# A change to a kernel

A Trainium2 kernel in Tile. Each change is traced through the code before it is run; then its result is given, and at the end why.

## The inputs

From the reference program:

~~~python
D_MODEL = 1024
BATCH = 1
SEQ = 256
DEPTH = 1
GRID_W = 64
CTX_LEN = 256
MLA_HEADS = 8
MLA_Q_RANK = 256
MLA_KV_RANK = 256
MLA_NOPE = 64
MLA_ROPE = 32
MLA_V = 64
MLA_SCALE = (MLA_NOPE + MLA_ROPE) ** -0.5
Q_BLOCK = 128
RET_HEADS = 4
RET_DK = 128
RET_DV = 128
RET_CHUNK = 128
D_FF = 2816
CONV_WIDTH = 3
ROPE_BASE = 10000.0
EPS = 1e-6
MLA_WIDTH = MLA_HEADS * MLA_V
RET_WIDTH = RET_HEADS * RET_DV
MIX_WIDTH = MLA_WIDTH + RET_WIDTH
IN_SIZES = (MLA_Q_RANK, MLA_KV_RANK, MLA_ROPE, RET_HEADS * RET_DK, RET_HEADS * RET_DK, RET_WIDTH, RET_WIDTH)
IN_SPLITS = tuple(int(v) for v in np.cumsum(IN_SIZES)[:-1])
IN_COLS = int(sum(IN_SIZES))
CHUNK = 64
D_MIX = D_MODEL
SWA_HEAD_DIM = 64
SWA_HEADS = (D_MIX // 2) // SWA_HEAD_DIM
SWA_KV_HEADS = 2
SWA_WIDTH = SWA_HEADS * SWA_HEAD_DIM
SWA_KV_WIDTH = SWA_KV_HEADS * SWA_HEAD_DIM
WINDOW = 128
WINDOW_CHUNKS = WINDOW // CHUNK
HGRN_HEAD_DIM = 128
HGRN_WIDTH = D_MIX - SWA_WIDTH
D_IN = sum(IN_SIZES_2)
MEM_LEN = 256
def setup_inputs(seed=0):
    out = dict(first_inputs(seed))
    for name, value in second_inputs(seed + 1).items():
        if name != "x":
            out[name + "_2"] = value
    return out
def setup_inputs(seed=0):
    import zlib
    import numpy as np
    out = dict(_drawn_inputs(seed))
    spreads = {}
    factors = {'g_norm1': 7.161,
     'g_q': 8.0,
     'g_kv': 8.0,
     'g_ret': 8.0,
     'g_norm2': 6.408,
     'conv_b': 6.005,
     'sinks_2': 64.0,
     'hgrn_lb_2': 5.966}
    for name, (base, spread) in spreads.items():
        noise = np.random.default_rng([zlib.crc32(name.encode()), seed]).standard_normal(out[name].shape)
        drawn = base * np.exp(spread * noise) if base else spread * noise
        out[name] = __import__('jax').numpy.asarray(drawn.astype(out[name].dtype))
    for name, factor in factors.items():
        out[name] = (out[name] * factor).astype(out[name].dtype)
    return out
~~~

## The kernel

This version passes the check below. Parts that the changes do not touch are left out, as marked.

~~~python
import math
from contextlib import ExitStack
import numpy as np
import concourse.bass as bass
import concourse.tile as tile
from concourse import mybir
F32 = mybir.dt.float32
F32R = mybir.dt.float32r
BF16 = mybir.dt.bfloat16
U32 = mybir.dt.uint32
AF = mybir.ActivationFunctionType
ALU = mybir.AluOpType
AX = mybir.AxisListType
PSUM = bass.MemoryType.PSUM
P = 128
T = 256
D = 1024
KD = D // P
FF = 2816
KF = FF // P
EPS = 1e-6
LAG = 6
FM_COLS = {}
# ... lines 24 to 29 left out
NFM = _o
ROW_COLS = {}
_o = 0
for _n, _w in (("g_ret", 512), ("onorm", 128), ("sinks", 8), ("ret_decay", 8), ("g_final", 1024),
               ("g_mix_post", 1024), ("g_x_post", 1024), ("g_ffn_post", 1024), ("b_ada", 6144)):
    ROW_COLS[_n] = (_o, _o + _w)
    _o += _w
NROW = _o
CST = {}
_o = 0
for _n, _w in (("ident", 128), ("mcos", 64), ("msin", 64), ("rcos", 128), ("rsin", 256), ("wexp", 4),
               ("rpos", 384), ("rneg", 384), ("ipos", 256)):
    CST[_n] = (_o, _o + _w)
    _o += _w
NCST1 = _o
NC1 = CST["rpos"][0]
CST2 = {}
_o = 0
for _n, _w in (("causal", 128), ("swa", 256)):
    CST2[_n] = (_o, _o + _w)
    _o += _w
NCST2 = _o
def body(tc, A, out):
    nc = tc.nc
    es = ExitStack()
    with es:
        _body(nc, tc, A, out, es)
def _body(nc, tc, A, out, es):
    pool = lambda name, bufs=1, **kw: es.enter_context(tc.tile_pool(name=name, bufs=bufs, **kw))
    cp = pool("cp")
    ps = pool("ps", space=PSUM)
    sm = pool("sm", bufs=6)
    per = pool("per")
    def acc_tile():
        return ps.tile([P, 512], F32, tag="acc", name="acc", bufs=4)
    def tr_tile():
        return ps.tile([P, 512], F32, tag="tr", name="tr", bufs=2)
    def at_tile():
        return ps.tile([P, 512], F32, tag="at", name="at", bufs=2)
    def small(w=1, tag="sm", bufs=None):
        kw = {} if bufs is None else {"bufs": bufs}
        return sm.tile([P, w], F32, tag=f"{tag}{w}", name=f"{tag}{w}", **kw)
    fm = cp.tile([P, NFM], F32, name="fm")
    nc.sync.dma_start(fm, A["fm"])
    FM = lambda n, i=None: (fm[:, FM_COLS[n][0]:FM_COLS[n][1]] if i is None
                            else fm[:, FM_COLS[n][0] + i:FM_COLS[n][0] + i + 1])
    def bc_row(dst, name, a=0, b=None):
        o, e = ROW_COLS[name]
        e = e if b is None else o + b
        o = o + a
        nc.sync.dma_start(dst, A["rows"][0:1, o:e].broadcast_to([P, e - o]))
    mhalf = cp.tile([P, 8], F32, name="mhalf")
    nc.vector.memset(mhalf, -0.5)
    ones = cp.tile([P, P], F32, name="ones")
    nc.vector.memset(ones, 1.0)
    ident = cp.tile([P, P], F32, name="ident")
    nc.sync.dma_start(ident, A["cst1"][:, 0:128])
    junk = cp.tile([P, 512], BF16, name="junk")
    def finish_rstd(ss, n, w=1, mul=None):
        r = small(w, "rs")
        nc.gpsimd.tensor_scalar(out=r, in0=ss, scalar1=1.0 / n, scalar2=EPS, op0=ALU.mult, op1=ALU.add)
        nc.gpsimd.tensor_tensor(out=r, in0=r, in1=mhalf[:, 0:w], op=ALU.pow)
        return r
    def rms(parts, n):
        parts = [p[:, i:min(i + 512, p.shape[-1])] for p in parts for i in range(0, p.shape[-1], 512)]
        ss = small(len(parts), "ss")
        for i, a in enumerate(parts):
            w = a.shape[-1]
            nc.scalar.activation(junk[:, 0:w], a, AF.Square, accum_out=ss[:, i:i + 1])
        if len(parts) > 1:
            s1 = small(1, "ss")
            nc.vector.tensor_tensor(out=s1, in0=ss[:, 0:1], in1=ss[:, 1:2], op=ALU.add)
            ss = s1
        return finish_rstd(ss, n)
    def split_from(h, l, src):
        nc.scalar.copy(h, src)
        nc.vector.tensor_tensor(out=l, in0=src, in1=h.bitcast(F32), op=ALU.subtract)
    def transpose_split(src, dh, dl, nblk):
        for b in range(0, nblk, 4):
            m = min(4, nblk - b)
            t = tr_tile()
            for j in range(m):
                nc.tensor.transpose(t[:, j * P:(j + 1) * P], src[:, (b + j) * P:(b + j + 1) * P], ident)
            tv = t[:, 0:m * P].rearrange("p (j n) -> p j n", j=m)
            split_from(dh[:, b:b + m, :], dl[:, b:b + m, :], tv)
    class Xt:
        def __init__(self, pl, tag, nk, n, bufs):
            self.h = pl.tile([P, nk, n], F32R, tag=tag + "h", name=tag + "h", bufs=bufs)
            self.l = pl.tile([P, nk, n], F32R, tag=tag + "l", name=tag + "l", bufs=bufs)
        def half(self, t):
            return self.h[:, :, t * P:(t + 1) * P], self.l[:, :, t * P:(t + 1) * P]
    def mm3(accs, xh, xl, wh, wl, first, last):
        for i, a in enumerate(accs):
            nc.tensor.matmul(a, lhsT=xh, rhs=wh[i], start=first, stop=False)
        for i, a in enumerate(accs):
            nc.tensor.matmul(a, lhsT=xh, rhs=wl[i], start=False, stop=False)
        for i, a in enumerate(accs):
            nc.tensor.matmul(a, lhsT=xl, rhs=wh[i], start=False, stop=last)
    class Weights:
        def __init__(self, pl, nraw, nsplit):
            self.base, self.nraw, self.nsplit = pl, nraw, nsplit
            self.ext, self.next, self.n = None, 0, 0
        def extend(self, pl, nsplit):
            self.ext, self.next, self.n = pl, nsplit, 0
        def raw(self):
            return self.base.tile([P, 1024], F32, tag="raw", name="raw", bufs=self.nraw)
        def pair(self):
            n = self.n
            self.n += 1
            late = self.ext is not None and (n // self.next) % 2
            pl, tag, bufs = (self.ext, "x", self.next) if late else (self.base, "w", self.nsplit)
            return [pl.tile([P, 1024], F32R, tag=tag + c, name=tag + c, bufs=bufs) for c in "hl"]
        def unit(self, ap, nk, width, gains=None):
# ... lines 143 to 145 left out
            if nk == 1:
                nc.sync.dma_start(raw[:, 0:n], ap)
            else:
                nc.sync.dma_start(raw[:, 0:n].rearrange("p (k n) -> p k n", k=nk),
                                  ap.rearrange("(k p) n -> p k n", p=P))
            if gains is None:
                nc.scalar.copy(wh[:, 0:n], raw[:, 0:n])
                nc.vector.tensor_tensor(out=wl[:, 0:n], in0=raw[:, 0:n], in1=wh[:, 0:n].bitcast(F32),
                                        op=ALU.subtract)
            else:
                for k in range(nk):
                    s = slice(k * width, (k + 1) * width)
                    nc.scalar.activation(wh[:, s], raw[:, s], AF.Copy, scale=gains[k])
                    nc.vector.scalar_tensor_tensor(out=wl[:, s], in0=raw[:, s], scalar=gains[k],
                                                   in1=wh[:, s].bitcast(F32), op0=ALU.mult,
                                                   op1=ALU.subtract)
            return wh, wl
    class Unit:
        def __init__(self, W, ap, ks, width, gain=None):
            self.W, self.ap, self.ks, self.width, self.gain = W, ap, ks, width, gain
            self.t = None
        def get(self):
            if self.t is None:
                g = None if self.gain is None else [FM(self.gain, k) for k in self.ks]
                self.t = self.W().unit(self.ap, len(self.ks), self.width, g)
            return self.t
    def units_for(W, w, c0, width, K, gain=None):
        nk = max(1, min(K, 1024 // width))
        res = []
        for k in range(0, K, nk):
            res.append(Unit(W, w[k * P:(k + nk) * P, c0:c0 + width], list(range(k, k + nk)), width, gain))
        return res
    def gemm_unit(accs, xs, u, K):
        wh, wl = u.get()
        for j, k in enumerate(u.ks):
            o = j * u.width
            step = u.width if u.width <= 512 else 512
            whs = [wh[:, o + i:o + i + step] for i in range(0, u.width, step)]
            wls = [wl[:, o + i:o + i + step] for i in range(0, u.width, step)]
            mm3(accs, xs[0][:, k, :], xs[1][:, k, :], whs, wls, k == 0, k == K - 1)
    xr = [per.tile([P, D], F32, name=f"xr{t}") for t in range(2)]
    KV = lambda shape, dt=F32: per.tile(list(shape), dt, tag="kv", name="kv", bufs=4)
    kTm = [KV((P, 4, T)) for _ in range(2)]
    vm = [KV((P, D)) for _ in range(2)]
    A2 = per.tile([P, 8], F32, name="A2")
    B2 = per.tile([P, 8], F32, name="B2")
    XT = lambda: Xt(per, "xT", 8, T, 2)
    bct = lambda: per.tile([P, D], F32, tag="bc", name="bc", bufs=2)
    WP = Weights(pool("wp"), 4, 4)
    W = lambda: WP
    silc = cp.tile([P, 8, 2], F32, name="silc")
    nc.scalar.activation(silc.rearrange("p k s -> p s k"), fm[:, 0:16].rearrange("p (s k) -> p s k", s=2), AF.Silu)
    with ExitStack() as e1:
        p1 = lambda name, bufs=1: e1.enter_context(tc.tile_pool(name=name, bufs=bufs))
        s = p1("s1")
        S8 = lambda shape=(P, 8, T), dt=F32: s.tile(list(shape), dt, tag="s8", name="s8", bufs=4)
        S4 = lambda shape=(P, 1024), dt=F32: s.tile(list(shape), dt, tag="s4", name="s4", bufs=9)
        S2 = lambda shape=(P, 512), dt=F32: s.tile(list(shape), dt, tag="s2", name="s2", bufs=5)
        S1 = lambda shape=(P, 256), dt=F32: s.tile(list(shape), dt, tag="s1k", name="s1k", bufs=4)
        c1 = s.tile([P, NC1 - 128], F32, name="c1")
        C1 = lambda n: c1[:, CST[n][0] - 128:CST[n][1] - 128]
        memr = []
        for t in range(2):
            m = S4()
            nc.sync.dma_start(m, A["mem"][t * P:(t + 1) * P, :])
            memr.append(m)
        memT_h = S8(dt=F32R)
        memT_l = S8(dt=F32R)
        for t in range(2):
            r = rms([memr[t]], D)
            mn = S4()
            nc.scalar.activation(mn, memr[t], AF.Copy, scale=r)
            transpose_split(mn, memT_h[:, :, t * P:(t + 1) * P], memT_l[:, :, t * P:(t + 1) * P], 8)
        def ada_acc(g, eng=None):
            a = S4()
            nc.gpsimd.memset(a, 0.0)
            o = ROW_COLS["b_ada"][0] + g * 1024
            nc.sync.dma_start(a[0:1, :], A["rows"][0:1, o:o + 1024])
            return a
        def ada_unit(g, k, accs):
            raw = W().raw()
            nc.sync.dma_start(raw, A["w_ada"][k * P:(k + 1) * P, g * 1024:(g + 1) * 1024])
            for a, off in accs:
                nc.vector.scalar_tensor_tensor(out=a, in0=raw, scalar=silc[:, k, off:off + 1], in1=a,
                                               op0=ALU.mult, op1=ALU.add)
        def ada_fm(acc, dst):
            for b in range(0, 8, 4):
                t = tr_tile()
                for j in range(4):
                    nc.tensor.transpose(t[:, j * P:(j + 1) * P], acc[:, (b + j) * P:(b + j + 1) * P], ident)
                nc.vector.tensor_reduce(out=dst[:, b:b + 4], in_=t.rearrange("p (j n) -> p j n", j=4),
                                        axis=AX.X, op=ALU.add)
        def ada_bc(acc, dst):
            for i in range(2):
                t = tr_tile()
                nc.tensor.matmul(t, lhsT=ones, rhs=acc[:, i * 512:(i + 1) * 512], start=True, stop=True)
                nc.scalar.copy(dst[:, i * 512:(i + 1) * 512], t)
        def scale_gain(dst, sc, gname):
            nc.vector.scalar_tensor_tensor(out=dst, in0=sc, scalar=1.0, in1=FM(gname), op0=ALU.add, op1=ALU.mult)
        acc0 = [ada_acc(0), ada_acc(0)]
        mem_steps = []
        for g in range(2):
            st = {}
            def k_step(u, i, g=g, st=st):
                if i == 0:
                    st["acc"] = [acc_tile(), acc_tile()]
                wh, wl = u.get()
                for j, k in enumerate(u.ks):
                    for wt, xt, fl in ((wh, memT_h, 0), (wh, memT_l, 1), (wl, memT_h, 2)):
                        for b in range(4):
                            nc.tensor.matmul(st["acc"][b // 2][:, (b % 2) * T:(b % 2 + 1) * T],
                                             lhsT=wt[:, j * 512 + b * P:j * 512 + (b + 1) * P],
                                             rhs=xt[:, k, :], start=k == 0 and fl == 0 and b % 2 == 0,
                                             stop=k == 7 and fl == 2, skip_group_check=True)
                if i == 3:
                    for b in range(2):
                        nc.scalar.copy(kTm[g][:, b * 2:b * 2 + 2, :],
                                       st["acc"][b].rearrange("p (j n) -> p j n", j=2))
            for i, u in enumerate(units_for(W, A["wk_x"], g * 512, 512, 8, "g_mem")):
                mem_steps.append(lambda u=u, i=i, f=k_step: f(u, i))
        for g in range(2):
            st = {}
            def v_step(u, i, g=g, st=st):
                if i == 0:
                    st["acc"] = [acc_tile(), acc_tile()]
                for t in range(2):
                    sl = slice(t * P, (t + 1) * P)
                    gemm_unit([st["acc"][t]], (memT_h[:, :, sl], memT_l[:, :, sl]), u, 8)
                    if i == 3:
                        nc.scalar.copy(vm[t][:, g * 512:(g + 1) * 512], st["acc"][t])
            for i, u in enumerate(units_for(W, A["wv_x"], g * 512, 512, 8, "g_mem")):
                mem_steps.append(lambda u=u, i=i, f=v_step: f(u, i))
        xnT = S8()
        cnT = S8()
        def norm_T(src, dst, t):
            r = rms([src], D)
            n = S4()
            nc.scalar.activation(n, src, AF.Copy, scale=r)
            for b in range(0, 8, 4):
                tt = tr_tile()
                for j in range(4):
                    nc.tensor.transpose(tt[:, j * P:(j + 1) * P], n[:, (b + j) * P:(b + j + 1) * P], ident)
                nc.scalar.copy(dst[:, b:b + 4, t * P:(t + 1) * P], tt.rearrange("p (j n) -> p j n", j=4))
        sc_ps = [at_tile() for _ in range(2)]
        def ada_pe(k):
            raw = W().raw()
            nc.sync.dma_start(raw, A["w_ada"][k * P:(k + 1) * P, 1024:2048])
            for i in range(2):
                nc.tensor.matmul(sc_ps[i][0:2, :], lhsT=silc[:, k, :], rhs=raw[:, i * 512:(i + 1) * 512],
                                 start=k == 0, stop=k == 7)
        n_mem = 0
        for i in range(16):
            if i == 3:
                for t in range(2):
                    nc.sync.dma_start(xr[t], A["x"][t * P:(t + 1) * P, :])
            if i == 6:
                ctxr = []
                for t in range(2):
                    m = S4()
                    nc.sync.dma_start(m, A["ctx"][t * P:(t + 1) * P, :])
                    ctxr.append(m)
            if i == 8:
                nc.sync.dma_start(c1, A["cst1"][:, 128:NC1])
            if i % 2 == 1:
                ada_unit(0, i // 2, [(acc0[0], 0), (acc0[1], 1)])
            else:
                ada_pe(i // 2)
            if i % 3 != 2 and n_mem < 10:
                mem_steps[n_mem]()
                n_mem += 1
            if i == 6:
                for t in range(2):
                    norm_T(xr[t], xnT, t)
            if i == 9:
                for t in range(2):
                    norm_T(ctxr[t], cnT, t)
        scr = S4((2, 1024))
        for i in range(2):
            nc.scalar.copy(scr[:, i * 512:(i + 1) * 512], sc_ps[i][0:2, :])
        sct = tr_tile()
        for k in range(8):
            nc.tensor.transpose(sct[:, 2 * k:2 * k + 2], scr[:, k * P:(k + 1) * P], ident[0:2, 0:2])
        sc1 = small(16, "sc1", 1)
        for i in range(2):
            nc.vector.tensor_tensor(out=sc1[:, i * 8:i * 8 + 8], in0=sct[:, 0:16].rearrange("p (k s) -> p k s", s=2)[:, :, i],
                                    in1=FM("b_sc1"), op=ALU.add)
        def mod_split(xnT, acc_sh, sc, nm):
            sh = small(8, "mod" + nm, 1)
            ada_fm(acc_sh, sh)
            scale_gain(sc, sc, "g_norm1")
            X = XT()
            for k in range(8):
                nc.vector.tensor_scalar(out=xnT[:, k, :], in0=xnT[:, k, :], scalar1=sc[:, k:k + 1],
                                        scalar2=sh[:, k:k + 1], op0=ALU.mult, op1=ALU.add)
                if k % 4 == 3:
                    q = slice(k - 3, k + 1)
                    split_from(X.h[:, q, :], X.l[:, q, :], xnT[:, q, :])
            return X
        hx = mod_split(xnT, acc0[0], sc1[:, 0:8], "x")
        mem_steps[10]()
        mem_steps[11]()
        hc = mod_split(cnT, acc0[1], sc1[:, 8:16], "c")
        rdec = cp.tile([P, 8], F32, name="rdec")
        bc_row(rdec, "ret_decay")
        lg = cp.tile([P, 8], F32, name="lg")
        nc.scalar.activation(lg, rdec, AF.Exp)
        nc.vector.tensor_scalar(out=lg, in0=lg, scalar1=-1.0, scalar2=None, op0=ALU.mult)
        wst = cp.tile([P, 2, 2, 4], F32, name="wst")
        for d in range(2):
            for jc in range(2):
                nc.vector.tensor_scalar(out=wst[:, d, jc, :], in0=lg[:, d * 4:d * 4 + 4],
                                        scalar1=C1("wexp")[:, d * 2 + jc:d * 2 + jc + 1], scalar2=None, op0=ALU.mult)
        nc.scalar.activation(wst, wst, AF.Exp)
        rqT = S4((P, 4, T))
        rkT = S4((P, 4, T))
        vx = S4((P, 2, 512))
        vc = S4((P, 2, 512))
        kcf = S4((P, 2, 512))
        kcb = S4((P, 2, 512))
        ada_queue = [(g, k) for g in (2, 4, 3) for k in range(8)]
        ada_cur = {}
        gt1 = bct()
        def ada_tick(n=1):
            for _ in range(n):
                if not ada_queue:
                    return
                g, k = ada_queue.pop(0)
                if k == 0:
                    ada_cur[g] = ada_acc(g)
                ada_unit(g, k, [(ada_cur[g], 0)])
                if k == 7:
                    a = ada_cur[g]
                    if g == 2:
                        ada_bc(a, gt1)
                    elif g == 3:
                        ada_fm(a, B2)
                    else:
                        ada_fm(a, A2)
                        scale_gain(A2, A2, "g_norm2")
        def proj(c0, width, toks, ticks=(1, 0)):
            us = units_for(W, A["w_in"], c0, width, 8)
            accs = [[acc_tile()] for _ in toks]
            for i, u in enumerate(us):
                for a, xs in zip(accs, toks):
                    gemm_unit([a[0][:, 0:width]], xs, u, 8)
                ada_tick(ticks[i % 2])
            return [a[0] for a in accs]
        TX = [hx.half(0), hx.half(1)]
        TC = [hc.half(0), hc.half(1)]
        def ret_rope(acc, t, dstT):
            t1 = S2()
            t2 = S2()
            av = acc.rearrange("p (h s n) -> p h s n", h=4, s=2)
            t1v = t1.rearrange("p (h s n) -> p (h s) n", h=4, s=2)
            t2v = t2.rearrange("p (h s n) -> p h s n", h=4, s=2)
            cosb = C1("rcos")[:, t * 64:(t + 1) * 64].unsqueeze(1).broadcast_to([P, 8, 64])
            nc.vector.tensor_tensor(out=t1v, in0=acc.rearrange("p (h n) -> p h n", h=8), in1=cosb, op=ALU.mult)
            for sd in range(2):
                sn = C1("rsin")[:, t * 128 + sd * 64:t * 128 + (sd + 1) * 64].unsqueeze(1).broadcast_to([P, 4, 64])
                nc.vector.tensor_tensor(out=t2v[:, :, sd, :], in0=av[:, :, 1 - sd, :], in1=sn, op=ALU.mult)
            nc.vector.tensor_tensor(out=t1, in0=t1, in1=t2, op=ALU.add)
            tt = tr_tile()
            for h in range(4):
                nc.tensor.transpose(tt[:, h * P:(h + 1) * P], t1[:, h * P:(h + 1) * P], ident)
            nc.scalar.copy(dstT[:, :, t * P:(t + 1) * P], tt.rearrange("p (h n) -> p h n", h=4))
        for i in range(12, 16):
            mem_steps[i]()
        accs = proj(544, 512, TX)
        for t in range(2):
            ret_rope(accs[t], t, rqT)
# ... lines 416 to 419 left out
        for u in us:
            wh, wl = u.get()
            k = u.ks[0]
            for t in range(2):
                xh, xl = TX[t][0][:, k, :], TX[t][1][:, k, :]
                mm3([aq[t][:, 0:256], akv[t][:, 0:288]], xh, xl, [wh[:, 0:256], wh[:, 256:544]],
                    [wl[:, 0:256], wl[:, 256:544]], k == 0, k == 7)
# ... lines 427 to 435 left out
        kpe = s.tile([P, 4, 32], F32, name="kpe")
        for t in range(2):
# ... lines 438 to 445 left out
            transpose_split(cq, cqT_h[:, :, t * P:(t + 1) * P], cqT_l[:, :, t * P:(t + 1) * P], 2)
        def rope32(dst, src, t, nh):
            cb = C1("mcos")[:, t * 32:(t + 1) * 32]
            sb = C1("msin")[:, t * 32:(t + 1) * 32]
            t1 = S1((P, nh, 32))
            t2 = S1((P, nh, 2, 2, 8))
            nc.vector.tensor_tensor(out=t1, in0=src, in1=cb.unsqueeze(1).broadcast_to([P, nh, 32]), op=ALU.mult)
            sv = src.rearrange("p h (r s e) -> p h r s e", r=2, s=2)
            sn = sb.rearrange("p (r s e) -> p r s e", r=2, s=2)
            for sd in range(2):
                nc.vector.tensor_tensor(out=t2[:, :, :, sd, :], in0=sv[:, :, :, 1 - sd, :],
                                        in1=sn[:, :, sd, :].unsqueeze(1).broadcast_to([P, nh, 2, 8]), op=ALU.mult)
            nc.vector.tensor_tensor(out=dst, in0=t1, in1=t2.rearrange("p h r s e -> p h (r s e)"), op=ALU.add)
# ... lines 459 to 520 left out
        SC = 96.0 ** -0.5
        def mla_half(t):
            o = acc_tile()
            sums = small(8, "sums")
            for h in range(8):
                sc = at_tile()
                nc.tensor.matmul(sc, lhsT=qTa[0:96, h, t * P:(t + 1) * P], rhs=kTa[h // 4][0:96, h % 4, :],
                                 start=True, stop=True)
                mx = small(1, "mx")
                nc.vector.tensor_reduce(out=mx, in_=sc, axis=AX.X, op=ALU.max)
                nc.vector.tensor_scalar(out=mx, in0=mx, scalar1=-SC, scalar2=None, op0=ALU.mult)
                pr = S2()
                nc.scalar.activation(pr, sc, AF.Exp, scale=SC, bias=mx, accum_out=sums[:, h:h + 1])
                tt = tr_tile()
                for j in range(4):
                    nc.tensor.transpose(tt[:, j * P:(j + 1) * P], pr[:, j * P:(j + 1) * P], ident)
                pT = S2()
                if h % 2:
                    nc.scalar.copy(pT, tt)
                else:
                    nc.vector.tensor_copy(pT, tt)
                for j in range(4):
# ... lines 543 to 550 left out
        mla_half(0)
        accs = proj(1056, 512, TX + TC, (2, 1))
        for t in range(2):
            ret_rope(accs[t], t, rkT)
        for t in range(2):
            for d, dst in ((0, kcf), (1, kcb)):
                nc.vector.tensor_tensor(out=dst[:, t, :].rearrange("p (h e) -> p h e", h=4),
                                        in0=accs[2 + t].rearrange("p (h e) -> p h e", h=4),
                                        in1=wst[:, d, t, :].unsqueeze(2).broadcast_to([P, 4, P]), op=ALU.mult)
        accs = proj(1568, 512, TX + TC, (2, 1))
        for t in range(2):
            nc.scalar.copy(vx[:, t, :], accs[t])
        for t in range(2):
            nc.scalar.copy(vc[:, t, :], accs[2 + t])
        mla_half(1)
        KS = 128.0 ** -0.5
        yn = S4((P, 2, 512))
        cr = S4()
        nc.sync.dma_start(cr, A["cst1"][:, NC1:NCST1])
        ipos = cr[:, 768:1024]
        ineg = S1()
        nc.vector.tensor_scalar(out=ineg, in0=ipos, scalar1=-1.0, scalar2=float(T + 1), op0=ALU.mult, op1=ALU.add)
        for h in range(4):
            hs = slice(h * P, (h + 1) * P)
            st = at_tile()
            for d, kc_ in ((0, kcf), (1, kcb)):
                for jc in range(2):
                    nc.tensor.matmul(st[:, d * P:(d + 1) * P], lhsT=kc_[:, jc, hs], rhs=vc[:, jc, hs],
                                     start=jc == 0, stop=jc == 1)
            sts = S1()
            nc.scalar.copy(sts, st[:, 0:256])
            qf = S1()
            qb = S1()
            nc.scalar.activation(qf, ipos, AF.Exp, scale=lg[:, h:h + 1])
            nc.scalar.activation(qb, ineg, AF.Exp, scale=lg[:, 4 + h:5 + h])
            nc.vector.tensor_tensor(out=qf, in0=qf, in1=rqT[:, h, :], op=ALU.mult)
            nc.vector.tensor_tensor(out=qb, in0=qb, in1=rqT[:, h, :], op=ALU.mult)
            ds_ = S2((P, 384))
            nc.vector.tensor_scalar(out=ds_, in0=cr[:, 384:768], scalar1=lg[:, 4 + h:5 + h], scalar2=None, op0=ALU.mult)
            nc.vector.scalar_tensor_tensor(out=ds_, in0=cr[:, 0:384], scalar=lg[:, h:h + 1], in1=ds_,
                                           op0=ALU.mult, op1=ALU.add)
            nc.scalar.activation(ds_, ds_, AF.Exp)
            at = at_tile()
            for jc in range(2):
                nc.tensor.matmul(at[:, jc * T:(jc + 1) * T], lhsT=rkT[:, h, jc * P:(jc + 1) * P], rhs=rqT[:, h, :],
                                 start=True, stop=True)
            aw = S2((P, 2, T))
            for jc in range(2):
                o = 128 - 128 * jc
                nc.vector.tensor_tensor(out=aw[:, jc, :], in0=at[:, jc * T:(jc + 1) * T],
# ... lines 601 to 604 left out
            for t in range(2):
                ts_ = slice(t * P, (t + 1) * P)
                y = yp[:, ts_]
                nc.tensor.matmul(y, lhsT=aw[:, 0, ts_], rhs=vx[:, 0, hs], start=True, stop=False)
                nc.tensor.matmul(y, lhsT=aw[:, 1, ts_], rhs=vx[:, 1, hs], start=False, stop=False)
                nc.tensor.matmul(y, lhsT=qf[:, ts_], rhs=sts[:, 0:P], start=False, stop=False)
                nc.tensor.matmul(y, lhsT=qb[:, ts_], rhs=sts[:, P:2 * P], start=False, stop=True)
            for t in range(2):
                nc.vector.bn_stats(out=bn[:, t * 6:t * 6 + 6], in_=yp[:, t * P:(t + 1) * P])
                nc.vector.bn_aggr(out=mv[:, t * 2:t * 2 + 2], in_=bn[:, t * 6:t * 6 + 6])
            rs = small(2, "grs", 2)
            nc.gpsimd.tensor_scalar(out=rs, in0=mv.rearrange("p (h s) -> p h s", s=2)[:, :, 1], scalar1=KS * KS,
                                    scalar2=EPS, op0=ALU.mult, op1=ALU.add)
            nc.gpsimd.tensor_tensor(out=rs, in0=rs, in1=mhalf[:, 0:2], op=ALU.pow)
            nc.gpsimd.tensor_scalar(out=rs, in0=rs, scalar1=KS, scalar2=None, op0=ALU.mult)
            for t in range(2):
                nc.vector.tensor_scalar(out=yn[:, t, hs], in0=yp[:, t * P:(t + 1) * P], scalar1=mv[:, 2 * t:2 * t + 1],
                                        scalar2=rs[:, t:t + 1], op0=ALU.subtract, op1=ALU.mult)
        gret = S2()
        bc_row(gret, "g_ret")
        accs = proj(2080, 512, TX, (0, 0))
        for t in range(2):
            gate = S2()
            nc.scalar.activation(gate, accs[t], AF.Silu)
            nc.vector.tensor_tensor(out=gate, in0=gate, in1=gret, op=ALU.mult)
            nc.vector.tensor_tensor(out=yn[:, t, :], in0=yn[:, t, :], in1=gate, op=ALU.mult)
            transpose_split(yn[:, t, :], oX.h[:, 4:8, t * P:(t + 1) * P], oX.l[:, 4:8, t * P:(t + 1) * P], 4)
        ada_tick(100)
    WP.extend(pool("wx"), 4)
    s2 = pool("s2")
    G4 = lambda shape=(P, 1024), dt=F32: s2.tile(list(shape), dt, tag="g4", name="g4", bufs=11)
    S2 = lambda shape=(P, 512), dt=F32: s2.tile(list(shape), dt, tag="t2", name="t2", bufs=3)
    c2 = s2.tile([P, NCST2], F32, name="c2")
    nc.sync.dma_start(c2, A["cst2"])
    C2 = lambda n: c2[:, CST2[n][0]:CST2[n][1]]
    shared = {}
    def once(name, f):
        if name not in shared:
            shared[name] = f()
        return shared[name]
    def drive(gens, lag):
        g0, g1 = gens
        n = 0
        live0 = live1 = True
        while live0 or live1:
            if live0:
                live0 = next(g0, "end") != "end"
            n += 1
            if live1 and (n > lag or not live0):
                live1 = next(g1, "end") != "end"
    def gemm(units, xs, K, nacc, width=512):
        accs = [acc_tile() for _ in range(nacc)]
        for u in units:
            gemm_unit([a[:, 0:width] for a in accs], xs, u, K)
            yield
        return accs
# ... lines 661 to 663 left out
    def seg1(t):
        accs = yield from gemm(wout_units, oX.half(t), 8, 2)
        for i in range(2):
            c = slice(i * 512, (i + 1) * 512)
            tmp = S2()
            nc.vector.tensor_tensor(out=tmp, in0=accs[i], in1=gt1[:, c], op=ALU.mult)
            nc.vector.tensor_tensor(out=xr[t][:, c], in0=xr[t][:, c], in1=tmp, op=ALU.add)
        r = rms([xr[t]], D)
        xn = G4()
        nc.scalar.activation(xn, xr[t], AF.Copy, scale=r)
        for b in range(0, 8, 4):
            tt = tr_tile()
            for j in range(4):
                nc.tensor.transpose(tt[:, j * P:(j + 1) * P], xn[:, (b + j) * P:(b + j + 1) * P], ident)
            hf = S2()
            for j in range(4):
                nc.vector.tensor_scalar(out=hf[:, j * P:(j + 1) * P], in0=tt[:, j * P:(j + 1) * P],
                                        scalar1=A2[:, b + j:b + j + 1], scalar2=B2[:, b + j:b + j + 1],
                                        op0=ALU.mult, op1=ALU.add)
            sl = (slice(None), slice(b, b + 4), slice(t * P, (t + 1) * P))
            split_from(h2.h[sl], h2.l[sl], hf.rearrange("p (j n) -> p j n", j=4))
        yield
        for part in range(2):
            a, = yield from gemm(up0_units[part], h2.half(t), 8, 1)
            u0 = once(f"u0{part}", lambda: G4((P, 2, 512)))
            nc.scalar.copy(u0[:, t, :], a)
    drive([seg1(0), seg1(1)], LAG)
    gt2 = bct()
    def conv_block(acc, f, dst):
        nc.scalar.activation(dst, acc, AF.Identity, scale=FM("conv1", f), bias=FM("conv_b", f))
        nc.vector.scalar_tensor_tensor(out=dst[:, 1:T], in0=acc[:, 0:T - 1], scalar=FM("conv0", f),
                                       in1=dst[:, 1:T], op0=ALU.mult, op1=ALU.add)
        nc.vector.scalar_tensor_tensor(out=dst[:, 0:T - 1], in0=acc[:, 1:T], scalar=FM("conv2", f),
                                       in1=dst[:, 0:T - 1], op0=ALU.mult, op1=ALU.add)
    def ffn_up(g):
        width = 512 if g < 5 else 256
        nb = width // P
        ya = G4((P, 4, T))
        yg = G4((P, 4, T))
        for part, dst in ((0, ya), (1, yg)):
            accs = [(tr_tile if part == 0 else at_tile)() for _ in range(nb // 2)]
            if g == 0:
                for b in range(nb):
                    for t in range(2):
                        nc.tensor.transpose(accs[b // 2][:, (b % 2) * T + t * P:(b % 2) * T + (t + 1) * P],
                                            shared[f"u0{part}"][:, t, b * P:(b + 1) * P], ident)
            for u in units_for(W, A["w_up"], part * FF + g * 512, width, 8) if g else ():
                wh, wl = u.get()
                for j, k in enumerate(u.ks):
                    for wt, xt, fl in ((wh, h2.h, 0), (wh, h2.l, 1), (wl, h2.h, 2)):
                        for b in range(nb):
                            nc.tensor.matmul(accs[b // 2][:, (b % 2) * T:(b % 2 + 1) * T],
                                             lhsT=wt[:, j * width + b * P:j * width + (b + 1) * P],
                                             rhs=xt[:, k, :], start=k == 0 and fl == 0 and b % 2 == 0,
                                             stop=k == 7 and fl == 2, skip_group_check=True)
            for b in range(nb):
                conv_block(accs[b // 2][:, (b % 2) * T:(b % 2 + 1) * T], part * KF + g * 4 + b, dst[:, b, :])
        nc.scalar.activation(yg[:, 0:nb, :], yg[:, 0:nb, :], AF.Silu)
        nc.vector.tensor_tensor(out=ya[:, 0:nb, :], in0=ya[:, 0:nb, :], in1=yg[:, 0:nb, :], op=ALU.mult)
        hh = G4((P, 4, T), F32R)
        hl = G4((P, 4, T), F32R)
        split_from(hh[:, 0:nb, :], hl[:, 0:nb, :], ya[:, 0:nb, :])
        return hh, hl
    def ffn_down(u, t, hT, accs):
        k = u.ks[0]
        hh, hl = hT[k // 4]
        sl = slice(t * P, (t + 1) * P)
        wh, wl = u.get()
        mm3(accs, hh[:, k % 4, sl], hl[:, k % 4, sl], [wh[:, 0:512], wh[:, 512:1024]],
            [wl[:, 0:512], wl[:, 512:1024]], k == 0, k == KF - 1)
    acc5 = [None]
    def ada5(k):
        if k == 0:
            acc5[0] = G4()
            nc.gpsimd.memset(acc5[0], 0.0)
            o = ROW_COLS["b_ada"][0] + 5 * 1024
            nc.sync.dma_start(acc5[0][0:1, :], A["rows"][0:1, o:o + 1024])
        raw = W().raw()
        nc.sync.dma_start(raw, A["w_ada"][k * P:(k + 1) * P, 5 * 1024:6 * 1024])
        nc.vector.scalar_tensor_tensor(out=acc5[0], in0=raw, scalar=silc[:, k, 0:1], in1=acc5[0],
                                       op0=ALU.mult, op1=ALU.add)
        if k == 7:
            for i in range(2):
                t = tr_tile()
                nc.tensor.matmul(t, lhsT=ones, rhs=acc5[0][:, i * 512:(i + 1) * 512], start=True, stop=True)
                nc.scalar.copy(gt2[:, i * 512:(i + 1) * 512], t)
    wdown_units = units_for(W, A["w_down"], 0, 1024, KF)
    hT1 = []
    dacc = [[acc_tile(), acc_tile()] for _ in range(2)]
    for g in range(6):
        hT1.append(ffn_up(g))
        if 1 <= g < 5:
            for u in wdown_units[4 * g - 4:4 * g]:
                for t in range(2):
                    ffn_down(u, t, hT1, dacc[t])
            if g < 3:
                for k in range(4 * g - 4, 4 * g):
                    ada5(k)
    ones_w2 = {
        "w_in": [units_for(W, A["w_in_2"], c0, w, 8, "g_mix_pre")
                 for c0, w in ((0, 512), (512, 256), (768, 512), (1280, 512), (1792, 512), (2304, 512))],
        "w_out": units_for(W, A["w_out_2"], 0, 1024, 8),
        "wq": units_for(W, A["wq_x"], 0, 1024, 8, "g_x_pre"),
        "wo": units_for(W, A["wo_x"], 0, 1024, 8),
        "gate": [units_for(W, A["w_gate"], g * 512, 512 if g < 5 else 256, 8, "g_ffn_pre") for g in range(6)],
        "up": [units_for(W, A["w_up2"], g * 512, 512 if g < 5 else 256, 8, "g_ffn_pre") for g in range(6)],
        "down": units_for(W, A["w_down2"], 0, 1024, KF),
    }
    bcs = {}
    def bc_once(name):
        if name not in bcs:
            bcs[name] = bct()
            bc_row(bcs[name], name)
        return bcs[name]
    onb = s2.tile([P, P], F32, name="onb")
    bc_row(onb, "onorm")
    snk = s2.tile([P, 8], F32, name="snk")
    bc_row(snk, "sinks")
    lbd = cp.tile([P, 8], F32, name="lbd")
    l0, l1 = FM("lb0"), FM("lb1")
    lmx = cp.tile([P, 4], F32, name="lmx")
    nc.vector.tensor_tensor(out=lmx, in0=l0, in1=l1, op=ALU.max)
    nc.vector.tensor_tensor(out=lbd[:, 0:4], in0=l0, in1=lmx, op=ALU.subtract)
    nc.vector.tensor_tensor(out=lbd[:, 4:8], in0=l1, in1=lmx, op=ALU.subtract)
    nc.scalar.activation(lbd, lbd, AF.Exp)
    nc.vector.tensor_tensor(out=lmx, in0=lbd[:, 0:4], in1=lbd[:, 4:8], op=ALU.add)
    nc.vector.reciprocal(lmx, lmx)
    lb = cp.tile([P, 4], F32, name="lb")
    lbm = cp.tile([P, 4], F32, name="lbm")
    nc.vector.tensor_tensor(out=lb, in0=lbd[:, 0:4], in1=lmx, op=ALU.mult)
    nc.vector.tensor_scalar(out=lbm, in0=lb, scalar1=-1.0, scalar2=1.0, op0=ALU.mult, op1=ALU.add)
    ATs = s2.tile([P, 512], F32, name="ATs")
    nc.gpsimd.memset(ATs, 0.0)
    def pair():
        g4 = G4()
        return g4[:, 0:512], g4[:, 512:1024]
    def post_norm(t, accs, gname):
        r = rms(accs, D)
        g = bc_once(gname)
        for i in range(2):
            c = slice(i * 512, (i + 1) * 512)
            tmp = S2()
            nc.vector.scalar_tensor_tensor(out=tmp, in0=accs[i], scalar=r, in1=g[:, c], op0=ALU.mult, op1=ALU.mult)
            nc.vector.tensor_tensor(out=xr[t][:, c], in0=xr[t][:, c], in1=tmp, op=ALU.add)
    def state():
        a, b = G4(), G4()
        return ([a[:, 0:512], a[:, 512:1024], b[:, 0:512]], b[:, 512:768],
                b[:, 768:1024].rearrange("p (c n) -> p c n", c=2))
# ... lines 812 to 841 left out
        nc.scalar.activation(ks, d1, AF.Exp, scale=-1.0)
# ... lines 843 to 855 left out
        at = at_tile()
# ... lines 857 to 903 left out
    def hgrn3(t, yh, gh):
        ts_ = slice(t * P, (t + 1) * P)
        nc.vector.tensor_tensor(out=yh, in0=yh, in1=gh, op=ALU.mult)
        yX = once("yX", XT)
        transpose_split(yh, yX.h[:, 4:8, ts_], yX.l[:, 4:8, ts_], 4)
# ... lines 909 to 1018 left out
        accs = dacc[t]
# ... lines 1020 to 1059 left out
        accs = yield from gemm(ones_w2["w_out"], shared["yX"].half(t), 8, 2)
# ... lines 1061 to 1065 left out
        accs = yield from gemm(ones_w2["wq"], u2.half(t), 8, 2)
        yield from xattn(t, accs, r)
        accs = yield from gemm(ones_w2["wo"], shared["oxX"].half(t), 8, 2)
# ... lines 1069 to 1088 left out
        accs = [acc_tile() for _ in range(2)]
# ... lines 1090 to 1099 left out
    def ang(p, dim):
        inv = (f(10000.0) ** (-np.arange(0, dim, 2, dtype=f) / f(dim))).astype(f)
        return (p.astype(f)[:, None] * inv[None, :]).astype(f)
# ... lines 1103 to 1135 left out
    rows = {"g_ret": g("g_ret"), "onorm": g("hgrn_onorm_2"), "sinks": g("sinks_2"),
            "ret_decay": g("ret_decay"), "g_final": g("g_final"), "g_mix_post": g("g_mix_post_2"),
            "g_x_post": g("g_x_post_2"), "g_ffn_post": g("g_ffn_post_2"), "b_ada": g("b_ada")}
# ... lines 1139 to 1153 left out
def kernel(**inputs):
# ... lines 1155 to 1159 left out
    for name, a in _layout(inputs).items():
        arrays[f"in_{name}_dram"] = a
        aps[name] = nc.dram_tensor(f"in_{name}_dram", a.shape, mybir.dt.from_np(a.dtype), kind="ExternalInput").ap()
    out = nc.dram_tensor("out_0_dram", (T, D), F32, kind="ExternalOutput").ap()
# ... lines 1164 to 1168 left out
~~~

## The check

Each version is built for the chip and then run in the instruction-level simulator with its race detector on. The run must end, and the outputs must be finite and agree with the reference within bounds. A version can fail by a data race, a semaphore race, a deadlock, NaN or inf, wrong values, a read of memory that it has not written, or a refusal by the build. The simulator fills memory that was never written with NaN and refuses most reads of bytes that still belong to an earlier tile. Tile gives a tile its slot at its first write; tiles of one tag take their slots in the order in which the code first writes them, while other ready work may be reordered; a deadlock over slots is found when the kernel is built.

## Change 1, to the kernel above

~~~diff
--- before.py
+++ after.py
@@ -58,7 +58,7 @@
     pool = lambda name, bufs=1, **kw: es.enter_context(tc.tile_pool(name=name, bufs=bufs, **kw))
     cp = pool("cp")
     ps = pool("ps", space=PSUM)
-    sm = pool("sm", bufs=6)
+    sm = pool("sm", bufs=3)
     per = pool("per")
     def acc_tile():
         return ps.tile([P, 512], F32, tag="acc", name="acc", bufs=4)
@@ -191,7 +191,7 @@
     B2 = per.tile([P, 8], F32, name="B2")
     XT = lambda: Xt(per, "xT", 8, T, 2)
     bct = lambda: per.tile([P, D], F32, tag="bc", name="bc", bufs=2)
-    WP = Weights(pool("wp"), 4, 4)
+    WP = Weights(pool("wp"), 5, 4)
     W = lambda: WP
     silc = cp.tile([P, 8, 2], F32, name="silc")
     nc.scalar.activation(silc.rearrange("p k s -> p s k"), fm[:, 0:16].rearrange("p (s k) -> p s k", s=2), AF.Silu)
@@ -201,7 +201,7 @@
         S8 = lambda shape=(P, 8, T), dt=F32: s.tile(list(shape), dt, tag="s8", name="s8", bufs=4)
         S4 = lambda shape=(P, 1024), dt=F32: s.tile(list(shape), dt, tag="s4", name="s4", bufs=9)
         S2 = lambda shape=(P, 512), dt=F32: s.tile(list(shape), dt, tag="s2", name="s2", bufs=5)
-        S1 = lambda shape=(P, 256), dt=F32: s.tile(list(shape), dt, tag="s1k", name="s1k", bufs=4)
+        S1 = lambda shape=(P, 256), dt=F32: s.tile(list(shape), dt, tag="s1k", name="s1k", bufs=3)
         c1 = s.tile([P, NC1 - 128], F32, name="c1")
         C1 = lambda n: c1[:, CST[n][0] - 128:CST[n][1] - 128]
         memr = []
@@ -232,9 +232,9 @@
             for b in range(0, 8, 4):
                 t = tr_tile()
                 for j in range(4):
-                    nc.tensor.transpose(t[:, j * P:(j + 1) * P], acc[:, (b + j) * P:(b + j + 1) * P], ident)
-                nc.vector.tensor_reduce(out=dst[:, b:b + 4], in_=t.rearrange("p (j n) -> p j n", j=4),
-                                        axis=AX.X, op=ALU.add)
+                    nc.tensor.matmul(t[:, j:j + 1], lhsT=acc[:, (b + j) * P:(b + j + 1) * P], rhs=ones[:, 0:1],
+                                     start=True, stop=True)
+                nc.vector.tensor_copy(dst[:, b:b + 4], t[:, 0:4])
         def ada_bc(acc, dst):
             for i in range(2):
                 t = tr_tile()
@@ -335,8 +335,12 @@
             scale_gain(sc, sc, "g_norm1")
             X = XT()
             for k in range(8):
-                nc.vector.tensor_scalar(out=xnT[:, k, :], in0=xnT[:, k, :], scalar1=sc[:, k:k + 1],
-                                        scalar2=sh[:, k:k + 1], op0=ALU.mult, op1=ALU.add)
+                if k % 2:
+                    nc.scalar.activation(xnT[:, k, :], xnT[:, k, :], AF.Identity, scale=sc[:, k:k + 1],
+                                         bias=sh[:, k:k + 1])
+                else:
+                    nc.vector.tensor_scalar(out=xnT[:, k, :], in0=xnT[:, k, :], scalar1=sc[:, k:k + 1],
+                                            scalar2=sh[:, k:k + 1], op0=ALU.mult, op1=ALU.add)
                 if k % 4 == 3:
                     q = slice(k - 3, k + 1)
                     split_from(X.h[:, q, :], X.l[:, q, :], xnT[:, q, :])
@@ -362,9 +366,10 @@
         vc = S4((P, 2, 512))
         kcf = S4((P, 2, 512))
         kcb = S4((P, 2, 512))
-        ada_queue = [(g, k) for g in (2, 4, 3) for k in range(8)]
+        ada_queue = [(g, k) for g in (2, 4, 3, 5) for k in range(8)]
         ada_cur = {}
         gt1 = bct()
+        gt2 = bct()
         def ada_tick(n=1):
             for _ in range(n):
                 if not ada_queue:
@@ -377,6 +382,8 @@
                     a = ada_cur[g]
                     if g == 2:
                         ada_bc(a, gt1)
+                    elif g == 5:
+                        ada_bc(a, gt2)
                     elif g == 3:
                         ada_fm(a, B2)
                     else:
@@ -568,8 +575,6 @@
         cr = S4()
         nc.sync.dma_start(cr, A["cst1"][:, NC1:NCST1])
         ipos = cr[:, 768:1024]
-        ineg = S1()
-        nc.vector.tensor_scalar(out=ineg, in0=ipos, scalar1=-1.0, scalar2=float(T + 1), op0=ALU.mult, op1=ALU.add)
         for h in range(4):
             hs = slice(h * P, (h + 1) * P)
             st = at_tile()
@@ -582,7 +587,8 @@
             qf = S1()
             qb = S1()
             nc.scalar.activation(qf, ipos, AF.Exp, scale=lg[:, h:h + 1])
-            nc.scalar.activation(qb, ineg, AF.Exp, scale=lg[:, 4 + h:5 + h])
+            nc.vector.tensor_scalar(out=qb, in0=ipos, scalar1=-1.0, scalar2=float(T + 1), op0=ALU.mult, op1=ALU.add)
+            nc.scalar.activation(qb, qb, AF.Exp, scale=lg[:, 4 + h:5 + h])
             nc.vector.tensor_tensor(out=qf, in0=qf, in1=rqT[:, h, :], op=ALU.mult)
             nc.vector.tensor_tensor(out=qb, in0=qb, in1=rqT[:, h, :], op=ALU.mult)
             ds_ = S2((P, 384))
@@ -622,7 +628,7 @@
                                         scalar2=rs[:, t:t + 1], op0=ALU.subtract, op1=ALU.mult)
         gret = S2()
         bc_row(gret, "g_ret")
-        accs = proj(2080, 512, TX, (0, 0))
+        accs = proj(2080, 512, TX, (2, 2))
         for t in range(2):
             gate = S2()
             nc.scalar.activation(gate, accs[t], AF.Silu)
@@ -688,7 +694,6 @@
             u0 = once(f"u0{part}", lambda: G4((P, 2, 512)))
             nc.scalar.copy(u0[:, t, :], a)
     drive([seg1(0), seg1(1)], LAG)
-    gt2 = bct()
     def conv_block(acc, f, dst):
         nc.scalar.activation(dst, acc, AF.Identity, scale=FM("conv1", f), bias=FM("conv_b", f))
         nc.vector.scalar_tensor_tensor(out=dst[:, 1:T], in0=acc[:, 0:T - 1], scalar=FM("conv0", f),
@@ -731,22 +736,6 @@
         wh, wl = u.get()
         mm3(accs, hh[:, k % 4, sl], hl[:, k % 4, sl], [wh[:, 0:512], wh[:, 512:1024]],
             [wl[:, 0:512], wl[:, 512:1024]], k == 0, k == KF - 1)
-    acc5 = [None]
-    def ada5(k):
-        if k == 0:
-            acc5[0] = G4()
-            nc.gpsimd.memset(acc5[0], 0.0)
-            o = ROW_COLS["b_ada"][0] + 5 * 1024
-            nc.sync.dma_start(acc5[0][0:1, :], A["rows"][0:1, o:o + 1024])
-        raw = W().raw()
-        nc.sync.dma_start(raw, A["w_ada"][k * P:(k + 1) * P, 5 * 1024:6 * 1024])
-        nc.vector.scalar_tensor_tensor(out=acc5[0], in0=raw, scalar=silc[:, k, 0:1], in1=acc5[0],
-                                       op0=ALU.mult, op1=ALU.add)
-        if k == 7:
-            for i in range(2):
-                t = tr_tile()
-                nc.tensor.matmul(t, lhsT=ones, rhs=acc5[0][:, i * 512:(i + 1) * 512], start=True, stop=True)
-                nc.scalar.copy(gt2[:, i * 512:(i + 1) * 512], t)
     wdown_units = units_for(W, A["w_down"], 0, 1024, KF)
     hT1 = []
     dacc = [[acc_tile(), acc_tile()] for _ in range(2)]
@@ -756,9 +745,6 @@
             for u in wdown_units[4 * g - 4:4 * g]:
                 for t in range(2):
                     ffn_down(u, t, hT1, dacc[t])
-            if g < 3:
-                for k in range(4 * g - 4, 4 * g):
-                    ada5(k)
     ones_w2 = {
         "w_in": [units_for(W, A["w_in_2"], c0, w, 8, "g_mix_pre")
                  for c0, w in ((0, 512), (512, 256), (768, 512), (1280, 512), (1792, 512), (2304, 512))],
~~~

### Trace

1. The hunks, in order.
- `sm` pool default `bufs` 6→3: every `small` tag without its own count (`rs1`, `ss1`, `ss2`, `mx1`, `sums8`, others in left-out lines).
- `Weights(pool("wp"), 5, 4)`: tag `raw` 4→5 slots of 4096 B.
- `S1`: tag `s1k` 4→3 slots of 1024 B.
- `ada_fm`: four transposes and a reduce become four N=1 matmuls against `ones[:, 0:1]` and a copy; tag `tr`.
- `mod_split`: odd k moves to ScalarE, in place on `xnT`.
- `ada_queue` gains g=5; `gt2 = bct()` moves up; g=5 ends in `ada_bc(a, gt2)`.
- `ineg` goes; `qb` is built from `ipos` per head.
- `proj(2080, ...)` ticks (0,0)→(2,2).
- The later `gt2 = bct()`, `ada5`, `acc5` and their calls go.

2. `ada_fm`. The matmul is `t[:, j:j+1]`, `lhsT=acc[:, (b+j)*P:(b+j+1)*P]`, `rhs=ones[:, 0:1]`. The Trainium skill (TensorE) gives `lhsT.T @ rhs`, so out[m,0] is the sum over the 128 partitions of acc[:, (b+j)*128+m]. The old form transposed the block and summed the free axis, which is the same number in the same place. All operands are F32 and both inputs are in SBUF; the output is one fp32 column of PSUM.

Does the second `start=True` in the same bank spoil column 0? The PSUM page says a `first_mm` matmul clears bits and not data, over the whole bank and the written quadrants. Each group here is one matmul, so no column accumulates after a clear. For b=0 the columns 0..3 are written, then `tensor_copy(dst[:, 0:4], t[:, 0:4])` reads exactly those four; for b=4 a new `tr` tile gives `dst[:, 4:8]`. Columns 4..511 are never read. `ones` is memset near the top. Closed by `t[:, 0:4]`.

3. `mod_split`. For k=1: `activation(xnT[:, 1, :], xnT[:, 1, :], AF.Identity, scale=sc[:, 1:2], bias=sh[:, 1:2])`. The function is `func(scale*in + bias)`, matching mult then add. `conv_block` shows `Identity` with pointer scale and bias as a written form, and both pointers are [P,1] F32 in SBUF. `sh` is written by `ada_fm`, `sc` by `scale_gain`, both earlier. At k=3, `split_from` reads k=0..3: two slices from VectorE and two from ScalarE; Tile orders both by tile access. The in-place access is whole-slice on the same addresses. No fault.

4. `ada_queue`. For g=5, k=0: `ada_acc(5)` reads row offset b_ada + 5120 to 6144, the end of the 6144-wide entry. `ada_unit` reads w_ada columns 5120:6144 with `silc[:, k, 0:1]`, as `ada5` did. At k=7 `ada_bc(a, gt2)` does the two ones-matmuls of `ada5` and copies them to `gt2`. Is g=5 caught by a wrong branch? The order is 2, 5, 3, else, so `else` still sees only g=4. Is `gt2` always written? `ada_tick(100)` drains the 32-entry queue before the scope ends, whatever the unseen ticks were.

5. Slots of `bc` (2). First writes go gt1 (g=2), then gt2 (g=5), then `bc_once` tiles. That is the order the old program had. `gt2` is held longer, but nothing else in `bc` is written between. `bc_once` needs gt1 released, and gt1's last read is in `seg1`, earlier than any call to `bc_once`. Closed.

6. Slots of `s4` (9). Does the acc for g=5 overfill the tag? Queue groups are sequential, so one acc is live at a time from the ticks. During retention the live tiles are rqT, rkT, vx, vc, kcf, kcb (6), yn and cr (8), and at most one partly filled acc (9). `yn` takes its slot at its first write, after `cr`. After the head loop only `yn` and the acc remain, so in `proj(2080)` a finished g=3 acc and the new g=5 acc both fit. Printed ticks are 2 + 6 + 6 before retention and 4×2 in `proj(2080)`; others may stand in left-out lines, but the bound of nine holds for any split. Left-out lines could hold an `S4` of their own; none is printed across retention.

7. Slots of `s1k` (3). Per head: `sts`, `qf`, `qb`, first written in that order. Formerly `ineg` held a fourth across all heads; it is gone. For h=1, `sts` needs a slot from h=0, whose three tiles end with reads by the y matmuls of h=0, issued earlier on PE and needing nothing of h=1. `rope32` holds t1 and t2, and the first of the next pair can reuse them after the add. Its `dst` is a parameter whose origin is in part left out, so a third or fourth live `S1` there cannot be excluded by print.

8. `qb` values: `ipos * -1 + 257` on VectorE, then in-place `Exp` with `scale=lg[:, 4+h:5+h]`. This is the old `ineg` inside the same exponential. `cr` is live through all heads, since `cr[:, 384:768]` is read in each. `ipos` is not overwritten. Fine.

9. `sm` at 3. In `rms`, `ss2`, `ss1` and `rs1` each take one tile, and the first two are dead when the rstd exists. In `mla_half`, `mx` is used within its head and one `sums` is live per call. The two generators of `drive` can each keep an `r` over yields, as `xattn(t, accs, r)` shows: two long-lived `rs1`, plus one transient from `post_norm`, makes at most three. A fourth would need a second long-lived scalar in one generator; `seg2` and `xattn` are partly left out and none is printed. `sc1`, `mod*` and `grs` have their own counts.

10. Space, last phase, in bytes per partition. `per`: 8192 + 16384 + 64 + 32768 + 8192 = 65600. `wp`: 20480 + 32768 = 53248. `wx`: 32768. `s2`: 45056 + 6144 + 1536 + 512 + 32 + 2048 = 55328. Printed `cp` without `fm` is about 2400; the widths of `fm` are left out, and the names seen suggest about 1100. Sum near 210444 against about 208 KiB, leaving about 2.4 KB for `sm` and unseen tiles. Five printed `sm` tags at three slots of 32 B are 480 B. It fits on the printed lines, narrowly; halving `sm` offsets part of the growth.

First phase: 65600 + 53248 + 3500 + s1 (32768 + 36864 + 10240 + 3072 + 2064 + 512 = 85520) = 207868, leaving about 5 KB.

11. Removed block. `ada5` took a G4 tile, `raw` tiles and `tr` tiles; its removal frees slots and only `gt2` depended on it, now written earlier. `seg2` reads `gt2` under the same name from the enclosing scope. `raw` order is unchanged in kind, and the `pair` counter is untouched because ada uses only `raw()`.

12. Weighing. No arithmetic, bank or ordering fault follows from the printed lines. The riskiest new access is the fourfold `start=True` into one bank in `ada_fm`, closed by one-matmul groups and the read of `t[:, 0:4]`. What remains is slot counts of 3 in left-out code (a deadlock at build) and the narrow space total (a refusal). The forecast is a pass.

Verdict before the run: it passes the check (chance of passing: 77 in 100).

### Result

The version passed the check.

## Why change 1 passed

A near version deadlocked:

~~~text
DeadlockException: Deadlock detected!
Tile raw_2383 (needed by I-2384, InstDMACopy from kernel.py::227) is waiting for a slot of tag 'raw' (without tag= or offset=, a tile's tag is its name) of pool 'wp' (bufs=5); all of that tag's slots are held by raw_2332, raw_2335, raw_2356, raw_2359, raw_2380.
Tile s1k_2103 (needed by I-2105, InstActivation from kernel.py::592) is waiting for a slot of tag 's1k' (without tag= or offset=, a tile's tag is its name) of pool 's1' (bufs=3); all of that tag's slots are held by s1k_2093, s1k_2100, s1k_2102.
[cut]
~~~

From that version to this one:

~~~diff
--- before.py
+++ after.py
@@ -576,6 +576,4 @@
         nc.sync.dma_start(cr, A["cst1"][:, NC1:NCST1])
         ipos = cr[:, 768:1024]
-        ineg = S1()
-        nc.vector.tensor_scalar(out=ineg, in0=ipos, scalar1=-1.0, scalar2=float(T + 1), op0=ALU.mult, op1=ALU.add)
         for h in range(4):
             hs = slice(h * P, (h + 1) * P)
@@ -590,5 +588,6 @@
             qb = S1()
             nc.scalar.activation(qf, ipos, AF.Exp, scale=lg[:, h:h + 1])
-            nc.scalar.activation(qb, ineg, AF.Exp, scale=lg[:, 4 + h:5 + h])
+            nc.vector.tensor_scalar(out=qb, in0=ipos, scalar1=-1.0, scalar2=float(T + 1), op0=ALU.mult, op1=ALU.add)
+            nc.scalar.activation(qb, qb, AF.Exp, scale=lg[:, 4 + h:5 + h])
             nc.vector.tensor_tensor(out=qf, in0=qf, in1=rqT[:, h, :], op=ALU.mult)
             nc.vector.tensor_tensor(out=qb, in0=qb, in1=rqT[:, h, :], op=ALU.mult)
~~~

The easiest place to break was tag `s1k` of pool `s1`, cut from 4 slots to 3. Each retention head first writes `sts`, `qf`, then `qb`, so one head alone fills three slots.

In the near version `ineg = S1()` was written before the loop and read by every head's `nc.scalar.activation(qb, ineg, ...)`, so it kept one slot throughout. Its message shows `s1k_2103`, needed by I-2105, an InstActivation, waiting while s1k_2093, s1k_2100 and s1k_2102 hold the tag. By the diff's hunk header, line 592 of the near version is the `qb` activation, so by write order this is `qb` waiting on `ineg`, `sts` and `qf`. The cycle is closed: `ineg` is freed only after its `qb` readers, and `sts` and `qf` only after y matmuls that stand behind or use `qb`. The `raw` wait in the same message is likely a consequence.

The passing version writes `out=qb, in0=ipos` and exponentiates in place. `ipos` lies in `cr`, tag `s4`, so no fourth `s1k` tile exists. The next head's `sts` waits only for matmuls already issued. The value is unchanged: `-ipos + 257`, then `Exp` with the same scale.

The deciding rule, from the message: a tile waits until a slot of its tag is free. The deadlock is found at build, so nothing of the near version reaches a chip; the pass settles nothing about the chip.

The trace in hindsight. The forecast was right. Step 7 decided it: `sts`, `qf`, `qb` are three, and "`ineg` held a fourth across all heads; it is gone". The near run confirms that count.

The space sums recount to 210444 and 207868 bytes, with the `fm` width estimated. Step 12 ranked the `start=True` groups as riskiest, while the near run points to `s1k`.

Step 11's "`seg2` reads `gt2`" is unprinted. Step 6's g=3/g=5 overlap in `proj(2080)` depends on unseen ticks: the printed ones reach 14 + 8 = 22 of 32. Steps 7, 9 and 10 also left doubts in unprinted lines; the pass settles, at the build, the slot counts and the space.

To carry over. When a tag's slot count is cut, count the tiles one loop trip holds together, and add any tile written before the loop and read in every trip; here `ineg` made four against three slots, and building `qb` in place made three.
